# A change to a kernel

A Trainium2 kernel in raw Bass. Each change is traced through the code before it is run; then its result is given, and at the end why.

## The inputs

From the reference program:

~~~python
D_MODEL = 1024
BATCH = 1
SEQ = 512
DEPTH = 1
POOL_WIDTH = D_MODEL // 2
POOL_WINDOWS = (2, 4, 8, 16)
N_POOL_GROUPS = len(POOL_WINDOWS)
POOL_GROUP = POOL_WIDTH // N_POOL_GROUPS
HEAD_DIM = 64
N_HEADS = (D_MODEL // 2) // HEAD_DIM
N_KV = 2
HEADS_PER_KV = N_HEADS // N_KV
Q_WIDTH = N_HEADS * HEAD_DIM
KV_WIDTH = N_KV * HEAD_DIM
CMP_STRIDE = 16
CMP_BLOCK = 2 * CMP_STRIDE
CMP_HIDDEN = 4 * HEAD_DIM
SLC_BLOCK = 64
N_SELECT = 16
WINDOW = 512
Q_BLOCK = SLC_BLOCK
ALIBI_MAX = 8.0
MIX_SIZES = (POOL_WIDTH, Q_WIDTH, KV_WIDTH, KV_WIDTH, KV_WIDTH, KV_WIDTH, KV_WIDTH, KV_WIDTH, 3 * N_HEADS, 2 * D_MODEL)
MIX_IN = sum(MIX_SIZES)
V_SLOTS = (3, 5, 7)
D_FF = 2816
ALPHA = (2.0 * DEPTH) ** 0.25
BETA = (8.0 * DEPTH) ** -0.25
LN_EPS = 1e-5
NEG = -1e30
FORCE = 1e9
kernel_name = 'hybrid_pool_nsa_macaron_block'
~~~

The reference program's inputs, by name, type and shape:

~~~text
x: float32 [1, 512, 1024]
c: float32 [1, 1024]
ln_in_g: float32 [1024]
ln_in_b: float32 [1024]
w_ada: float32 [1, 1024, 9216]
b_ada: float32 [1, 9216]
ffn1_w_in: float32 [1, 1024, 5632]
ffn1_w_out: float32 [1, 2816, 1024]
ln1_g: float32 [1, 1024]
ln1_b: float32 [1, 1024]
w_mix_in: float32 [1, 1024, 3864]
pool_w: float32 [1, 4, 128, 128]
pool_scale: float32 [1, 512]
cmp_pos_k: float32 [1, 32, 64]
cmp_k_w1: float32 [1, 2048, 256]
cmp_k_w2: float32 [1, 256, 64]
cmp_pos_v: float32 [1, 32, 64]
cmp_v_w1: float32 [1, 2048, 256]
cmp_v_w2: float32 [1, 256, 64]
w_branch_a: float32 [1, 512, 1024]
w_branch_b: float32 [1, 512, 1024]
w_mix_out: float32 [1, 1024, 1024]
ln2_g: float32 [1, 1024]
ln2_b: float32 [1, 1024]
ffn2_w_in: float32 [1, 1024, 5632]
ffn2_w_out: float32 [1, 2816, 1024]
ln3_g: float32 [1, 1024]
ln3_b: float32 [1, 1024]
~~~

## The kernel

This version passes the check below. Parts that the changes do not touch are left out, as marked.

~~~python
import math
from contextlib import ExitStack
import numpy as np
import concourse.bass as bass
from concourse import mybir
F32 = mybir.dt.float32
F32R = mybir.dt.float32r
ALU = mybir.AluOpType
ACT = mybir.ActivationFunctionType
AX = mybir.AxisListType
P = 128
D = 1024
T = 512
KT = D // P
TT = T // P
# ... lines 16 to 44 left out
C_BADA, C_LNG, C_LNB, C_PSCALE, C_C = 0, 72, 104, 136, 140
N_COLS = 148
# ... lines 47 to 57 left out
HALF = T // 2
GROUP = 4
LATE = {1: [7], 2: [5, 6, 7]}
GROUP_BANK = {1: [0, 1, 2, 3], 2: [2, 3, 4, 5]}
SUM_BANK = 6
ROW_BANK = {1: [7, 5], 2: [7, 1]}
LOW_BANK = {1: 4, 2: 0}
SUMS_AT, ROWS_AT = ((4, 1), (4, 2)), (13, 5)
Z0 = {1: 0, 2: 7, 3: 12}
# ... lines 67 to 80 stand in the diff
O_X = SBUF_BASE
O_HHI = O_X + 4 * KT * T
O_HLO = O_HHI + 4 * KT * T
O_RAW = O_HLO + 4 * KT * T
O_WHI = O_RAW + 2 * 4096
# ... lines 86 to 89 left out
O_REGION = O_SCR + 4 * 2048
# ... lines 91 to 97 left out
def part(h):
    return slice(HALF * h, HALF * h + HALF)
def low_ready(L, h, k):
    if k in LOW_DVE[h]:
        return "dve", len(LOW_DVE[0] + LOW_DVE[1]) * (L - 1) + len(LOW_DVE[0]) * h + LOW_DVE[h].index(k) + 1
    return "pool", len(LOW_POOL[0] + LOW_POOL[1]) * (L - 1) + len(LOW_POOL[0]) * h + LOW_POOL[h].index(k) + 1
# ... lines 104 to 106 left out
def build(nc, xT, cols, ada_w, ada1, ffn_in, ffn_out, mix_w, pool_w, branch_w, mixout_w,
          w1, w2, pos, ident_in, dist_in, cbias_in, cmask_in, icnt_in, out):
    with ExitStack() as ctx:
        def at(name, shape, offset, dt=F32):
            return nc.alloc_sbuf_tensor_at(name, shape, dt, offset=offset)
        ctx.enter_context(nc.sbuf_tensor("whole", [P, 53200], F32))
        X = at("X", [P, KT, T], O_X)
# ... lines 114 to 122 left out
        hbuf = at("hbuf", [P, KT, T], O_REGION + 20480)
        act_hi = at("act_hi", [P, FT, T], O_REGION, F32R)
        act_lo = at("act_lo", [P, FT, T], O_REGION + FT * 2048, F32R)
        ada_first = [at(f"ada_first{k}", [P, KT, 2 * P], O_REGION + (8192 * k if k < 2 else 20480 + 8192 * k))
                     for k in range(KT)]
        R = O_REGION
# ... lines 129 to 135 stand in the diff
        V = at("V", [P, 2, TT, P], R + 12288)
        vT = at("vT", [P, 2, T], R + 16384)
        w1v = at("w1v", [P, PAIRS, 256], R)
        blocks = at("blocks", [P, 4 * 512 + 1], R + 20480)
        PT = at("PT", [P, 2, 2, PT_LEN], O_ADARAW)
        Pr = at("Pr", [P, 2, 2, P_LEN], R + 20480)
        pads = at("pads", [P, 4, 528], R + 30720)
        hidden = at("hidden", [P, 4, 64], R + 39168)
        cbias = at("cbias", [P, TT, HEADS, N_CMP], R + 40960)
        PcT = at("PcT", [P, GROUPS, T], R + 40960)
        dist = at("dist", [P, T], R + 45056)
        abias = [at("abias0", [P, 2, T], R + 47104), at("abias1", [P, 2, T], R + 16384)]
        Pc = at("Pc", [P, TT, HEADS, CPAD], R + 51200)
        cmask = at("cmask", [P, TT, CPAD], R + 55296)
        G = at("G", [P, TT, 24], R + 55808)
        nmax = at("nmax", [P, 64], R + 56192)
        psumv = at("psumv", [P, 64], R + 56448)
        pscl = at("pscl", [P, 64], R + 56704)
        cst = at("cst", [P, 3, 32], R + 56960)
        pool_hi = at("pool_hi", [P, 4, T], R + 57344, F32R)
        pool_lo = at("pool_lo", [P, 4, T], R + 65536, F32R)
        o_hi = at("o_hi", [P, 4, T], R + 73728, F32R)
        o_lo = at("o_lo", [P, 4, T], R + 81920, F32R)
        w1k = at("w1k", [P, PAIRS, 256], R + 73728)
        tokens = at("tokens", [P, TT, D], O_HHI)
        mixed_hi = at("mixed_hi", [P, KT, T], R, F32R)
        mixed_lo = at("mixed_lo", [P, KT, T], R + 16384, F32R)
        tab = at("tab", [P, 2, 2, T], R + 32768)
        o = O_CONST
        ident = at("ident", [P, P], o)
        ones = at("ones", [P, P], o + 512)
        VC = at("VC", [P, P], o + 1024)
        colv = at("colv", [P, N_COLS], o + 1536)
# ... lines 169 to 175 left out
        st = at("st", [P, 8, TT], o + 4352)
        colp = at("colp", [P, 24], o + 4480)
        inv = at("inv", [P, 4], o + 4576)
        assert o + 4592 <= 229376
        psum = ctx.enter_context(nc.psum_tensor("psum", [P, 8, T], F32))
        def bank(n, w=T):
            return psum[:, n, 0:w]
        def sem(name):
            return ctx.enter_context(nc.semaphore(name))
# ... lines 185 to 187 left out
        x_landed = [sem(f"x_landed{i}") for i in range(4)]
        ident_landed = sem("ident_landed")
# ... lines 190 to 200 left out
        ada_cols = sem("ada_cols")
        ada_taken = sem("ada_taken")
        dve_chain = sem("dve_chain")
        act_chain = sem("act_chain")
        s_added = sem("s_added")
# ... lines 206 to 221 stand in the diff
        first_cols = sem("first_cols")
        first_mod = sem("first_mod")
        last_columns = sem("last_columns")
        sq_last = sem("sq_last")
        q_last = sem("q_last")
# ... lines 227 to 236 left out
        std_done = sem("std_done")
# ... lines 238 to 313 left out
        def _(sp):
# ... lines 315 to 374 left out
            for i in range(4):
                sp.dma_start(X[:, 2 * i:2 * i + 2, :], xT[:, 2 * i:2 * i + 2, :]).then_inc(
# ... lines 377 to 419 left out
            for m in range(KT):
                if m in LAST_ACT:
                    sp.wait_ge(last_act, LAST_ACT.index(m) + 1)
                else:
                    sp.wait_ge(last_dve, m + 1 - sum(a < m for a in LAST_ACT))
                sp.dma_start(out[m, :, :], X[:, m, :]).then_inc(out_stored, 16)
            sp.wait_ge(out_stored, 16 * KT)
        @block.gpsimd
        def _(gp):
            gp.memset(ones[:, :], 1.0).then_inc(memset_done, 1)
            gp.memset(cpad[:, :, :], 0.0).then_inc(memset_done, 1)
            gp.memset(inv[:, 0:2], 0.5 / D)
            gp.memset(inv[:, 2:4], 1.0 / D).then_inc(memset_done, 1)
            def split(p, slot):
                gp.wait_ge(split_hi, p + 1)
                gp.tensor_tensor(w_lo[:, slot, :], raw[:, slot % 2, :], w_hi[:, slot, :].bitcast(F32),
                                 ALU.subtract).then_inc(split_done, 1)
# ... lines 437 to 464 left out
            def low(L, h, m):
                gp.wait_ge(h_hi_done, 8 + 16 * (L - 1) + 8 * h + m + 1)
                gp.tensor_tensor(h_lo[:, m, part(h)], hh[:, m, part(h)], h_hi[:, m, part(h)].bitcast(F32),
                                 ALU.subtract).then_inc(h_low_pool, 1)
            for L, end in ((1, B_MIX), (2, B_FFN2)):
                if L == 1:
                    splits(0, end + 3)
                if L == 2:
# ... lines 473 to 479 left out
                    for u in range(1, NPU):
# ... lines 481 to 483 left out
                        elif u < 7:
                            split(B_BRANCH + u - 3, (B_BRANCH + u - 3) % 4)
# ... lines 486 to 488 left out
                split(end + 3, 3)
# ... lines 490 to 496 left out
        def _(pe):
# ... lines 498 to 509 left out
            def turn_modulation(s, b, taken):
                need(pe, ada_taken, taken)
                for m in range(8):
                    ins = pe.transpose(psum[:, b + m // 4, (m % 4) * P:(m % 4) * P + P],
                                       acc[:, s, m * P:(m + 1) * P], ident[:, :])
# ... lines 515 to 522 left out
                for r in range(KT):
                    q = r % 4
                    ins = pe.matmul(psum[32 * q:32 * q + 32, b, 0:2 * P], cpad[:, r, :],
                                    ada_first[k][:, r, :], start=(r < 4), stop=(r >= 4))
                ins.then_inc(first_rows, 1)
            def first_modulation_cols(k):
# ... lines 529 to 559 stand in the diff
                    for t in tiles:
                        ins = pe.matmul(psum[:, b, col + 2 * t:col + 2 * t + 2], src[:, t * P:(t + 1) * P], inv[:, 2:4],
                                        start=True, stop=True)
                    return ins
                def turn(t, tiles):
                    for m in tiles:
                        ins = pe.transpose(psum[:, 2 * t + m // 4, (m % 4) * P:(m % 4) * P + P],
                                           X[:, m, t * P:(t + 1) * P], ident[:, :])
# ... lines 568 to 571 left out
                columns(7, 0, X[:, KT - 1, :]).then_inc(last_columns, 1)
                for h in range(2):
                    pe.wait_ge(q_last, h + 1)
                    columns(6, 2 * TT, scr[:, 1, :], (2 * h, 2 * h + 1)).then_inc(last_columns, 1)
                for half in range(2):
                    for t in range(TT):
# ... lines 578 to 580 left out
                for m in range(KT):
# ... lines 582 to 585 left out
                    for t in range(TT):
                        ins = pe.transpose(psum[:, 2 * (m % 4) + half, t * P:(t + 1) * P],
                                           tokens[:, t, m * P:(m + 1) * P], ident[:, :])
                    ins.then_inc(turned_back, 1)
            def turned_sums(L, h):
                late = len(LATE[L])
                for i, added in enumerate((sum_half, q_half)):
                    pe.wait_ge(added, ZH0[L] + late * (h + 1))
                    for t in range(2):
                        to = HALF * i + P * t
                        ins = pe.transpose(psum[:, SUM_BANK, to:to + P], scr[:, i, HALF * h + P * t:HALF * h + P * t + P],
                                           ident[:, :])
                ins.then_inc(stats_ready, 1)
            def rows(L, h):
                pe.wait_ge(stats_small, 2 * L + h + 1)
# ... lines 601 to 712 left out
                                    beside(1, 0, k)
                                k += 1
                else:
                    last_norm()
            pe.wait_ge(memset_done, 1)
# ... lines 718 to 729 stand in the diff
            feed_forward(1)
            pidx = {name: B_MIX + i for i, name in enumerate(MIX)}
            def k8_panel(name):
                n = MIX8.index(name)
                if name in ("q1", "q2"):
# ... lines 735 to 757 left out
            for t in range(TT):
                ins = pe.transpose(psum[:, 4, P * t:P * t + P], vT[:, 0, t * P:(t + 1) * P], ident[:, :])
# ... lines 760 to 763 left out
            for kt in range(HID_T):
                ins = pe.transpose(psum[:, 3, P * kt:P * kt + P], scr[:, 0, P * kt:P * kt + P], ident[:, :])
# ... lines 766 to 781 left out
            pe.wait_ge(act_evac, MIX8.index("q3") - 1)
# ... lines 783 to 790 left out
            def score(u, t):
                j, br = PAIR_UNITS[u]
                w = P * (t + 1)
                if u:
                    b = 2 * (t % 2)
                    pe.wait_ge(shifted, 2 * (4 * u + t - 1))
                    if u == 1 and t == 0:
                        pe.wait_ge(act_evac, MIX8.index("vwin") - 1)
                    if u == 1 and t == 1:
                        pe.wait_ge(v_taken, 2)
                else:
                    b = (2, 4, 6, 2)[t]
                    if t == 0:
                        pe.wait_ge(act_evac, MIX8.index("kslc") - 1)
# ... lines 805 to 830 left out
            for g in range(GROUPS):
                pe.wait_ge(act_evac, MIX8.index("vslc") - 1 + g)
# ... lines 833 to 960 left out
        def _(act):
            chain = [0]
            def link(ins):
                chain[0] += 1
                ins.then_inc(act_chain, 1)
                act.wait_ge(act_chain, chain[0])
            def split(p, slot, filled):
                act.wait_ge(raw_landed[slot % 2], 16 * filled)
                need(act, panels_used, p - 3)
                act.activation(w_hi[:, slot, :], raw[:, slot % 2, :], ACT.Copy).then_inc(split_hi, 1)
            todo = [0]
            def split_before(used):
                while todo[0] < min(used + 3, N_PANELS):
                    p = todo[0]
                    split(p, p % 4, loads_of(p))
# ... lines 976 to 979 left out
            def square(L, m):
                act.wait_ge(z_done, Z0[L] + m + 1)
                if m >= 2:
                    act.wait_ge(q_added, QA0[L] + max(m - 2, 1))
                act.activation(scr[:, 2 + m % 2, :], X[:, m, :], ACT.Square).then_inc(sq_done, 1)
            def first_row(k):
                act.wait_ge(first_rows, k + 1)
# ... lines 987 to 996 stand in the diff
                    act.activation(hbuf[:, m, :], X[:, m, :], ACT.Identity,
                                   bias=mod[:, 1, m:m + 1], scale=mod[:, 0, m:m + 1]).then_inc(h_made, 1)
                def make_hi(m):
                    act.wait_ge(h_made, m)
                    act.activation(h_hi[:, m, :], hbuf[:, m, :], ACT.Copy).then_inc(h_hi_done, 1)
                act.wait_ge(scaled, 1)
                act.activation(scr[:, 2, :], bank(2), ACT.Copy).then_inc(rows_copied, 1)
# ... lines 1004 to 1010 left out
                act.activation(scr[:, 3, :], bank(3), ACT.Copy).then_inc(rows_copied, 1)
                todo[0] = 1
                for m in range(KT):
                    for p in FIRST_SPLITS[m]:
                        split(p, p % 4, loads_of(p))
# ... lines 1016 to 1024 left out
            def scale_x(L, m):
                act.wait_ge(xhat_done, (8, 24, 40)[L] if L else m + 1)
                act.activation(X[:, m, :], X[:, m, :], ACT.Identity,
                               bias=mod[:, 3, m:m + 1], scale=mod[:, 2, m:m + 1]).then_inc(x_scaled, 1)
            def square_half(L, i, h):
# ... lines 1030 to 1034 left out
                to = psum[:, ROW_BANK[L][h], 0:HALF] if m == KT - 1 else scr[:, 2 + m % 2, part(h)]
                act.activation(to, X[:, m, part(h)], ACT.Square).then_inc(sq_half, 1)
            def norm_halves(L):
                p0 = (B_MIX, B_FFN2)[L - 1]
                late = len(LATE[L])
                def root(h):
                    act.wait_ge(var_done, 2 * L + h)
                    act.activation(psum[:, ROW_BANK[L][h], 10:12], psum[:, ROW_BANK[L][h], 8:10],
                                   ACT.Sqrt).then_inc(std_done, 1)
# ... lines 1044 to 1047 left out
                def make(h, m):
# ... lines 1049 to 1053 left out
                    act.activation(h_hi[:, m, part(h)], to, ACT.Copy).then_inc(h_hi_done, 1)
# ... lines 1055 to 1092 left out
            def last_norm():
                act.wait_ge(z_done, Z0[3] + 8)
                act.wait_ge(q_added, QA0[3] + 6)
                for h in range(2):
                    act.activation(scr[:, 3, part(h)], X[:, KT - 1, part(h)], ACT.Square).then_inc(sq_last, 1)
                act.wait_ge(var_done, 6)
                act.activation(st[:, 4, :], st[:, 3, :], ACT.Sqrt).then_inc(std_done, 1)
                act.wait_ge(shift_made, 1)
                for half in range(2):
                    for t in TOKEN_ACT:
                        act.wait_ge(tokens_turned, 4 * half + t + 1)
                        act.activation(tokens[:, t, 512 * half:512 * half + 512], bank(2 * t + half), ACT.Identity,
                                       bias=st[:, 7, t:t + 1], scale=st[:, 5, t:t + 1]).then_inc(tokens_act, 1)
# ... lines 1106 to 1110 left out
            def feed_forward(n):
                base, cb = in_base(n), chunk_base(n)
                def chunk(it, c2, b=None):
                    c = 2 * it + c2
                    if not (isinstance(c, int) and c == 0):
                        act.wait_ge(hidden_made, cb + c)
                        act.activation(act_hi[:, c - 1, :] if isinstance(c, int) else
                                       act_hi[:, bass.ds(c - 1, 1), :].rearrange("p o t -> p (o t)"),
                                       scr[:, 1 - c2, :], ACT.Copy).then_inc(act_hi_done, 1)
                    if b is None:
                        split(base + 2 * c + 3, (2 * c2 + 3) % 4, late_loads(base, 1) + c + 1)
# ... lines 1122 to 1125 left out
                    if b is None:
                        split(base + 2 * c + 4, 2 * c2, late_loads(base, 0) + c + 2)
# ... lines 1128 to 1144 left out
                split(p, p % 4, loads_of(p))
                act.wait_ge(panels_used, base + 7)
                chunk(1, 1, 6)
                split(p + 1, (p + 1) % 4, loads_of(p + 1))
# ... lines 1149 to 1151 left out
                todo[0] = base + IN_PANELS + 3
                act.wait_ge(hidden_made, cb + FT)
                act.activation(act_hi[:, FT - 1, :], scr[:, (FT - 1) % 2, :], ACT.Copy).then_inc(act_hi_done, 1)
            act.dma_start(colv[:, :], cols[:, :]).then_inc(cols_landed, 16)
            act.dma_start(ident[:, :], ident_in[:, :]).then_inc(ident_landed, 16)
# ... lines 1157 to 1165 stand in the diff
            for m in range(LATE[1][0]):
                split_before(B_FFN1 + IN_PANELS + 3 * m + 3)
                square(1, m)
            split_before(B_MIX - 2)
            norm_halves(1)
            def taken(name):
                return B_MIX + MIX.index(name) + 1
            def take_u(g):
                act.activation(pads[:, g % 2, 16:528], bank(2 + g), ACT.Copy).then_inc(act_evac, 1)
            def pool_high(g):
                act.wait_ge(pool_delta, g + 2)
                act.activation(pool_hi[:, g, :], pads[:, 2 + g % 2, 16:528], ACT.Copy).then_inc(pool_hi_done, 1)
            def take_q(j):
                wait_used(taken(f"q{j}"))
                act.activation(qT[:, j, :], bank(MIX_BANK[f"q{j}"]), ACT.Copy, scale=HEAD ** -0.5).then_inc(act_evac, 1)
# ... lines 1181 to 1199 left out
            act.activation(sq, hb, ACT.Square).then_inc(cmp_sq, 1)
# ... lines 1201 to 1205 left out
            def take_k(br, name):
                wait_used(taken(name))
                act.activation(kT[:, br, :], bank(MIX_BANK[name]), ACT.Copy).then_inc(act_evac, 1)
# ... lines 1209 to 1221 left out
            def take_turned(u, i):
# ... lines 1223 to 1229 left out
                act.activation(dst, src, ACT.Copy).then_inc(turned_act, 1)
            def take_heads(j):
                act.wait_ge(o_made, 2 * j + 2)
                act.activation(o_hi[:, j, :], bank(O_BANK), ACT.Copy).then_inc(o_hi_done, 1)
            for t in range(TT):
                exps(0, t)
            def take_v(v, name):
                act.wait_ge(panels_used, taken(name))
                act.activation(vT[:, v, :], bank(MIX_BANK[name]), ACT.Copy).then_inc(act_evac, 1)
            split_before(taken("vslc"))
            take_v(0, "vslc")
            for g in range(4):
                act.wait_ge(pool_mixed, g + 1) if g < 3 else act.wait_ge(panels_used, taken("poolw"))
                act.activation(pool_hi[:, g, :], bank(4 + g), ACT.Copy,
                               scale=colv[:, C_PSCALE + g:C_PSCALE + g + 1]).then_inc(poolout_hi, 1)
            split_before(B_BRANCH - 1)
            take_v(1, "vwin")
            for g in range(GROUPS):
                if g == 0:
                    act.wait_ge(v_turned, 1)
                    act.activation(V[:, 0, :, :].rearrange("p t c -> p (t c)"), bank(2), ACT.Copy).then_inc(v_taken, 1)
                act.wait_ge(cmp_PT, g + 1)
                act.activation(PcT[:, g, :], bank(4 + g), ACT.Copy).then_inc(cmp_PT_taken, 1)
# ... lines 1253 to 1270 left out
            for m in range(KT):
# ... lines 1272 to 1280 left out
                act.activation(mixed_hi[:, m, :], tab[:, m % 2, 0, :], ACT.Copy).then_inc(br_hi, 1)
# ... lines 1282 to 1295 left out
        def _(dve):
            chain = [0]
            def link(ins):
                chain[0] += 1
                ins.then_inc(dve_chain, 1)
                dve.wait_ge(dve_chain, chain[0])
            summed = [0]
            def sums(L, m):
# ... lines 1304 to 1309 left out
                a = X[:, 0, :] if m == 1 else scr[:, 0, :]
                dve.tensor_tensor(scr[:, 0, :], a, X[:, m, :], ALU.add).then_inc(s_added, 1)
            def squares(L, m):
                dve.wait_ge(sq_done, Q0[L] + m + 1)
# ... lines 1314 to 1316 left out
                dve.tensor_tensor(scr[:, 1, :], a, scr[:, 2 + m % 2, :], ALU.add).then_inc(q_added, 1)
            def modulation(b, chunk):
                for i in range(2):
                    ins = dve.tensor_reduce(colp[:, 4 * i:4 * i + 4],
                                            bank(b + i).rearrange("p (m c) -> p m c", c=P), AX.X, ALU.add)
                link(ins)
                dve.tensor_tensor(ada[:, 8 * chunk:8 * chunk + 8], colp[:, 0:8],
                                  colv[:, C_BADA + 8 * chunk:C_BADA + 8 * chunk + 8],
                                  ALU.add).then_inc(ada_taken, 1)
            def norm_columns(L):
                g = colv[:, C_LNG + 8 * L:C_LNG + 8 * L + 8]
                b = colv[:, C_LNB + 8 * L:C_LNB + 8 * L + 8]
                if L < 3:
                    sh = ada[:, 24 * L:24 * L + 8]
                    sc = ada[:, 24 * L + 8:24 * L + 16]
                    link(dve.tensor_scalar(mod[:, 5, :], sc, 1.0, None, ALU.add))
                    dve.scalar_tensor_tensor(mod[:, 0, :], mod[:, 5, :], -0.5, g, ALU.mult, ALU.mult)
                    link(dve.tensor_tensor(mod[:, 1, :], mod[:, 5, :], b, ALU.mult))
                    dve.tensor_scalar(mod[:, 2, :], g, -0.5 * ALPHA, None, ALU.mult)
                    dve.tensor_scalar(mod[:, 3, :], b, ALPHA, None, ALU.mult)
                    dve.tensor_tensor(mod[:, 1, :], mod[:, 1, :], sh, ALU.add).then_inc(mod_ready, 1)
                else:
# ... lines 1339 to 1350 stand in the diff
                link(dve.tensor_tensor(stats[:, 28:32], stats[:, 20:24], st[:, 6, :], ALU.mult))
                link(dve.tensor_tensor(stats[:, 32:36], stats[:, 28:32], st[:, 6, :], ALU.mult))
                dve.scalar_tensor_tensor(st[:, 5, :], stats[:, 32:36], 3.0, st[:, 6, :], ALU.subtract,
                                         ALU.mult).then_inc(stats_small, 1)
            def last_norm():
                dve.wait_ge(stats_ready, 5)
                link(dve.tensor_copy(st[:, 1, :], psum[:, 6, 0:2 * TT:2]))
                for h in range(2):
                    dve.wait_ge(sq_last, h + 1)
                    dve.tensor_tensor(scr[:, 1, part(h)], scr[:, 1, part(h)], scr[:, 3, part(h)],
                                      ALU.add).then_inc(q_last, 1)
                dve.wait_ge(last_columns, 1)
                dve.tensor_tensor(st[:, 0, :], st[:, 1, :], psum[:, 7, 0:2 * TT:2], ALU.add).then_inc(stats_small, 1)
                dve.wait_ge(stats_small, 2 * 3 + 1)
                link(dve.tensor_tensor(st[:, 2, :], st[:, 0, :], st[:, 0, :], ALU.mult))
                dve.wait_ge(last_columns, 3)
                link(dve.tensor_tensor(st[:, 3, :], psum[:, 6, 2 * TT:4 * TT:2], st[:, 2, :], ALU.subtract))
                dve.tensor_scalar(st[:, 3, :], st[:, 3, :], 0.0, EPS, ALU.max, ALU.add).then_inc(var_done, 1)
                dve.wait_ge(std_done, 6)
                link(dve.reciprocal(st[:, 5, :], st[:, 4, :]))
                link(dve.tensor_tensor(st[:, 6, :], st[:, 5, :], st[:, 5, :], ALU.mult))
                link(dve.tensor_tensor(st[:, 6, :], st[:, 6, :], st[:, 3, :], ALU.mult))
                dve.scalar_tensor_tensor(st[:, 5, :], st[:, 6, :], 3.0, st[:, 5, :], ALU.subtract,
                                         ALU.mult).then_inc(stats_small, 1)
            def late_bank(L, i, h):
                return 5 - h if L == 1 else (LATE[L][i] + h) % 2
            def late_part(L, i):
# ... lines 1378 to 1381 left out
                dve.tensor_tensor(scr[:, 0, :], scr[:, 0, :], X[:, m, :], ALU.add).then_inc(s_added, 1)
            def late_tile(L, i, h):
# ... lines 1384 to 1391 left out
                dve.scalar_tensor_tensor(X[:, m, part(h)], psum[:, late_bank(L, i, h), part(h)], mod[:, 4, m:m + 1],
                                         X[:, m, part(h)], ALU.mult, ALU.add).then_inc(z_half, 1)
            def late_sum(L, i, h):
# ... lines 1395 to 1397 left out
                dve.scalar_tensor_tensor(scr[:, 0, part(h)], psum[:, late_bank(L, i, h), part(h)], mod[:, 4, m:m + 1],
                                         scr[:, 0, part(h)], ALU.mult, ALU.add).then_inc(sum_half, 1)
            def late_square(L, i, h):
# ... lines 1401 to 1408 left out
                dve.tensor_tensor(scr[:, 1, part(h)], src, scr[:, 1, part(h)], ALU.add).then_inc(q_half, 1)
            def variance(L, h):
                ts = slice(2 * h, 2 * h + 2)
                stats = psum[:, ROW_BANK[L][h], 0:16]
# ... lines 1413 to 1420 left out
                dve.tensor_scalar(stats[:, 8:10], stats[:, 6:8], 0.0, EPS, ALU.max, ALU.add).then_inc(var_done, 1)
            def factor(L, h):
                ts = slice(2 * h, 2 * h + 2)
                stats = psum[:, ROW_BANK[L][h], 0:16]
                dve.wait_ge(std_done, 2 * L + h)
# ... lines 1426 to 1428 left out
                dve.scalar_tensor_tensor(st[:, 6, ts], stats[:, 14:16], 3.0, st[:, 5, ts], ALU.subtract,
                                         ALU.mult).then_inc(stats_small, 1)
            def normalize(L, h, m):
# ... lines 1432 to 1434 left out
                dve.tensor_tensor(X[:, m, part(h)], X[:, m, part(h)], psum[:, b, 0:HALF], ALU.subtract).then_inc(scaled, 1)
                dve.wait_ge(scaled, n)
                dve.tensor_tensor(X[:, m, part(h)], X[:, m, part(h)], psum[:, b, HALF:], ALU.mult).then_inc(xhat_done, 1)
# ... lines 1438 to 1442 left out
            def low(L, h, k):
                dve.wait_ge(h_hi_done, 8 + 16 * (L - 1) + 8 * h + k + 1)
                src = psum[:, SUM_BANK if k == 0 and h == 0 else LOW_BANK[L], 0:HALF]
                dve.tensor_tensor(h_lo[:, k, part(h)], src, h_hi[:, k, part(h)].bitcast(F32),
                                  ALU.subtract).then_inc(h_low_dve, 1)
# ... lines 1448 to 1494 left out
            def last_tokens():
                dve.wait_ge(stats_small, 2 * 3 + 2)
# ... lines 1497 to 1505 left out
                for m in range(KT):
                    if m not in LAST_ACT:
                        dve.wait_ge(turned_back, m + 1)
                        dve.tensor_scalar(X[:, m, :], bank(2 * (m % 4) + m // 4), mod[:, 2, m:m + 1],
                                          mod[:, 3, m:m + 1], ALU.mult, ALU.add).then_inc(last_dve, 1)
            def ada_unit(phase, step, q):
# ... lines 1512 to 1520 left out
                else:
                    dve.wait_ge(ada_used, u - N_ADA[phase] + 1)
                    dve.scalar_tensor_tensor(a, ada_raw[:, q % 3, :], sc, a, ALU.mult, ALU.add).then_inc(ada_used, 1)
            def feed_forward(n):
                base, cb = in_base(n), chunk_base(n)
                def lo(c, b):
# ... lines 1527 to 1532 left out
                    dve.tensor_tensor(lo_, scr[:, b, :], hi.bitcast(F32), ALU.subtract).then_inc(act_split, 1)
                def chunk(it, c2, with_ada, b=None):
# ... lines 1535 to 1538 left out
                    b0 = 2 * c2 if b is None else b
                    dve.scalar_tensor_tensor(scr[:, c2, :], scr[:, c2, :], 1.0, bank(b0),
                                             ALU.add, ALU.mult).then_inc(gated, 1)
# ... lines 1542 to 1549 left out
                    dve.tensor_tensor(scr[:, c2, :], scr[:, c2, :], bank(b0 + 1), ALU.mult).then_inc(hidden_made, 1)
# ... lines 1551 to 1564 left out
            def residual(L, gate_chunk, factor, used):
# ... lines 1566 to 1569 left out
                for m in range(tiles):
# ... lines 1571 to 1583 left out
                    dve.wait_ge(panels_used, used(m))
                    dve.wait_ge(x_scaled, 8 * (L - 1) + m + 1)
                    dve.scalar_tensor_tensor(X[:, m, :], bank(y_bank + m % 2), mod[:, 4, m:m + 1], X[:, m, :],
                                             ALU.mult, ALU.add).then_inc(z_done, 1)
                    sums(L, m)
                    if L < 3 and 1 <= m <= len(LATE[L]):
# ... lines 1590 to 1617 stand in the diff
                                         ALU.add, ALU.mult)
                dve.scalar_tensor_tensor(mod[:, 1, k:k + 1], shift_, colv[:, C_BADA + k:C_BADA + k + 1],
                                         mod[:, 5, k:k + 1], ALU.add, ALU.add).then_inc(first_mod, 1)
            def first_low(L, k):
                dve.wait_ge(h_hi_done, 8 * L + k + 1)
                dve.tensor_tensor(h_lo[:, k, :], hbuf[:, k, :], h_hi[:, k, :].bitcast(F32),
                                  ALU.subtract).then_inc(h_split, 1)
            def first_tile(m):
# ... lines 1626 to 1629 left out
                dve.tensor_tensor(X[:, m, :], X[:, m, :], scr[:, 2, :] if m else bank(2),
                                  ALU.subtract).then_inc(scaled, 1)
                if m == 0:
# ... lines 1633 to 1636 left out
                    for h in range(2):
                        dve.scalar_tensor_tensor(psum[:, 4 + h, part(h)], X[:, 0, part(h)], mod[:, 0, 0:1],
                                                 psum[:, 3, part(h)], ALU.mult, ALU.mult).then_inc(h0_made, 1)
                    for h in range(2):
                        dve.wait_ge(h_hi_done if h else h0_hi, 1)
                        ins = dve.scalar_tensor_tensor(h_lo[:, 0, part(h)], psum[:, 4 + h, part(h)], mod[:, 1, 0:1],
                                                       h_hi[:, 0, part(h)].bitcast(F32), ALU.add, ALU.subtract)
                    ins.then_inc(h_split, 1)
                dve.wait_ge(scaled, m + 1)
                dve.tensor_tensor(X[:, m, :], X[:, m, :], scr[:, 3, :] if m else bank(3),
# ... lines 1647 to 1686 left out
            for g, w in enumerate(WINDOWS):
# ... lines 1688 to 1704 left out
                dve.tensor_tensor(s[:, 16:32], head, u[:, 16:32], ALU.subtract).then_inc(pool_delta, 1)
                if g >= 1:
                    dve.wait_ge(pool_hi_done, g)
                    dve.tensor_tensor(pool_lo[:, g - 1, :], pads[:, 2 + (g - 1) % 2, 16:528],
                                      pool_hi[:, g - 1, :].bitcast(F32), ALU.subtract).then_inc(pool_split, 1)
            dve.wait_ge(pool_hi_done, 4)
            dve.tensor_tensor(pool_lo[:, 3, :], pads[:, 3, 16:528],
                              pool_hi[:, 3, :].bitcast(F32), ALU.subtract).then_inc(pool_split, 1)
# ... lines 1713 to 1719 left out
            dve.scalar_tensor_tensor(scr[:, 0, 0:256], sq, 1.0, hb, ALU.add, ALU.mult).then_inc(cmp_act, 1)
# ... lines 1721 to 1733 left out
            dve.tensor_scalar(G[:, :, :], gt, 0.5, 0.5, ALU.mult, ALU.add).then_inc(gates_taken, 1)
# ... lines 1735 to 1747 left out
            dve.tensor_tensor(Pm, Pm, over_blocks(cst[:, 0, :]), ALU.subtract).then_inc(cmp_shifted, 1)
# ... lines 1749 to 1786 left out
            def take_heads(j):
                dve.wait_ge(o_hi_done, j + 1)
                dve.tensor_tensor(o_lo[:, j, :], bank(O_BANK), o_hi[:, j, :].bitcast(F32),
                                  ALU.subtract).then_inc(o_split, 1)
# ... lines 1791 to 1803 left out
            for g in range(4):
                dve.wait_ge(poolout_hi, g + 1)
                dve.scalar_tensor_tensor(pool_lo[:, g, :], bank(4 + g), colv[:, C_PSCALE + g:C_PSCALE + g + 1],
                                         pool_hi[:, g, :].bitcast(F32), ALU.mult, ALU.subtract).then_inc(poolout_split, 1)
# ... lines 1808 to 1831 left out
            def mixed_lo_part(m):
                dve.wait_ge(br_hi, m + 1)
                dve.tensor_tensor(mixed_lo[:, m, :], tab[:, m % 2, 0, :], mixed_hi[:, m, :].bitcast(F32),
                                  ALU.subtract).then_inc(br_split, 1)
            for m in range(KT):
# ... lines 1837 to 1840 left out
                for q in range(2):
                    dve.wait_ge(br_tanh, 2 * m + q + 1)
                    dve.scalar_tensor_tensor(tab[:, m % 2, q, :], tab[:, m % 2, q, :], 1.0, bank(b + 2 + q),
                                             ALU.add, ALU.mult).then_inc(br_gated, 1)
                dve.wait_ge(br_gated, 2 * m + 2)
                dve.tensor_tensor(tab[:, m % 2, 0, :], tab[:, m % 2, 0, :], tab[:, m % 2, 1, :],
                                  ALU.add).then_inc(br_mixed, 1)
# ... lines 1848 to 1874 left out
def _mixer_columns():
    q0, kv0, g0 = 512, 1024, 1792
    br0 = g0 + 24
    at = {f"u{g}": np.arange(P) + P * g for g in range(4)}
# ... lines 1879 to 1881 left out
        at[n] = np.arange(P) + kv0 + P * i
# ... lines 1883 to 1921 left out
    ins = {}
    for name in arrays:
        arrays[name] = np.ascontiguousarray(arrays[name])
        ins[name] = nc.dram_tensor(f"in_{name}", arrays[name].shape, F32, kind="ExternalInput").ap()
# ... lines 1926 to 1931 left out
~~~

## The check

Each version is built for the chip and then run in the instruction-level simulator with its race detector on. The run must end, and the outputs must be finite and agree with the reference within bounds. A version can fail by a data race, a semaphore race, a deadlock, NaN or inf, wrong values, a read of memory that it has not written, or a refusal by the build. The simulator fills memory that was never written with NaN and refuses most reads of bytes that still belong to an earlier tile.

## Change 1, to the kernel above

~~~diff
--- before.py
+++ after.py
@@ -67,14 +67,16 @@
 ZH0 = {1: 0, 2: 2}
 S0 = {1: 0, 2: 7, 3: 14}
 QA0 = {1: 0, 2: 6, 3: 10}
-Q0 = {1: 4, 2: 11, 3: 16}
+Q0 = {1: 0, 2: 7, 3: 12}
 LOW_DVE = [[0, 5], [0]]
 LOW_POOL = [[k for k in range(KT) if k not in LOW_DVE[h]] for h in range(2)]
 FIRST_LOADS = [("a", 0), ("p", 0), ("a", 1), ("p", 1), ("a", 2), ("a", 3), ("p", 2), ("a", 4), ("a", 5), ("p", 3),
                ("a", 6), ("a", 7), ("p", 4), ("p", 5), ("p", 6)]
 FIRST_SPLITS = [[1], [2], [3], [4], [], [5], [6], []]
 AHEAD = 2
-WARM, WARM_AGAIN = 10, 5
+WARM, WARM_SUMS, WARM_AGAIN = 10, 2, 5
+SQ_ACT = [2, 4, 6]
+SQ_DVE = [m for m in range(KT) if m not in SQ_ACT]
 TOKEN_ACT = [1, 3]
 LAST_ACT = [0, 2, 4, 6]
 SBUF_BASE = 16512
@@ -129,7 +131,6 @@
         cpad = at("cpad", [P, KT, 32], R + 86016)
         arow = at("arow", [P, KT, 2 * P], O_ACC)
         sqsum = at("sqsum", [P, T], R + 16384)
-        pick = at("pick", [P, 2], R + 89088)
         first_b = at("first_b", [P, 8], R + 89600)
         qT = at("qT", [P, 4, T], R)
         kT = at("kT", [P, 2, T], R + 8192)
@@ -206,16 +207,17 @@
         q_added = sem("q_added")
         sq_done = sem("sq_done")
         x_squared = sem("x_squared")
+        x_squared_act = sem("x_squared_act")
         h0_made = sem("h0_made")
         h0_hi = sem("h0_hi")
         stats_ready = sem("stats_ready")
         stats_small = sem("stats_small")
         rows_ready = sem("rows_ready")
         rows_copied = sem("rows_copied")
-        pick_made = sem("pick_made")
         cpad_made = sem("cpad_made")
         x_summed = sem("x_summed")
         x_sums_taken = sem("x_sums_taken")
+        x_sums_act = sem("x_sums_act")
         x_stats = sem("x_stats")
         first_rows = sem("first_rows")
         first_rows_taken = sem("first_rows_taken")
@@ -529,31 +531,36 @@
                 b = 6 + k % 2
                 pe.wait_ge(first_rows_taken, k + 1)
                 for i in range(2):
-                    ins = pe.matmul(psum[:, b, 2 * P + 2 * i:2 * P + 2 * i + 2], arow[:, k, P * i:P * i + P],
-                                    ones[:, 0:2], start=True, stop=True)
+                    ins = pe.transpose(psum[:, b, 2 * P + P * i:3 * P + P * i], arow[:, k, P * i:P * i + P],
+                                       ident[:, :])
                 ins.then_inc(first_cols, 1)
             def first_norm():
+                part_of = inv[:, 2:3].broadcast_to([P, 32])
+                pe.wait_ge(memset_done, 3)
                 for m in range(KT):
                     if m % 2 == 0:
                         pe.wait_ge(x_landed[m // 2], 16)
                     q = 32 * (m % 2)
-                    pe.matmul(psum[q:q + 32, 0, :], ones[:, 0:32], X[:, m, :], start=(m < 2), stop=(m >= 6))
-                    pe.wait_ge(x_squared if m % 2 else sq_done, m // 2 + 1)
-                    ins = pe.matmul(psum[64 + q:96 + q, 0, :], ones[:, 0:32], hbuf[:, m, :],
+                    pe.matmul(psum[q:q + 32, 0, :], part_of, X[:, m, :], start=(m < 2), stop=(m >= 6))
+                    if m in SQ_ACT:
+                        pe.wait_ge(x_squared_act, SQ_ACT.index(m) + 1)
+                    else:
+                        pe.wait_ge(x_squared, SQ_DVE.index(m) + 1)
+                    ins = pe.matmul(psum[64 + q:96 + q, 0, :], part_of, hbuf[:, m, :],
                                     start=(m < 2), stop=(m >= 6))
                 ins.then_inc(x_summed, 1)
             def first_norm_columns():
-                pe.wait_ge(pick_made, 5)
-                pe.wait_ge(x_sums_taken, 1)
+                pe.wait_ge(ident_landed, 16)
                 for t in range(TT):
-                    ins = pe.matmul(psum[:, 1, 2 * t:2 * t + 2], sqsum[:, t * P:(t + 1) * P], pick[:, :],
-                                    start=True, stop=True)
+                    if t % 2 == 0:
+                        pe.wait_ge(x_sums_act if t else x_sums_taken, 1)
+                    ins = pe.transpose(psum[:, 1, t * P:(t + 1) * P], sqsum[:, t * P:(t + 1) * P], ident[:, :])
                 ins.then_inc(x_stats, 1)
             def first_norm_row(i):
                 pe.wait_ge(stats_small, i + 1)
                 for t in range(TT):
-                    ins = pe.matmul(psum[:, 2 + i, t * P:(t + 1) * P], st[:, (0, 5)[i], t:t + 1].broadcast_to([P, P]),
-                                    ident[:, :], start=True, stop=True)
+                    ins = pe.transpose(psum[:, 2 + i, t * P:(t + 1) * P],
+                                       st[:, (0, 5)[i], t:t + 1].broadcast_to([P, P]), ident[:, :])
                 ins.then_inc(rows_ready, 1)
             def last_norm():
                 def columns(b, col, src, tiles=range(TT)):
@@ -718,12 +725,13 @@
             for i in range(WARM):
                 pe.matmul(psum[:, 7, 0:P], ones[:, :], ones[:, :], start=True, stop=True)
             first_norm()
+            for i in range(WARM_SUMS):
+                pe.matmul(psum[:, 7, 0:P], ones[:, :], ones[:, :], start=True, stop=True)
             first_norm_columns()
+            first_norm_row(0)
             first_modulation_rows(0)
-            pe.wait_ge(ident_landed, 16)
-            first_norm_row(0)
+            first_norm_row(1)
             first_modulation_cols(0)
-            first_norm_row(1)
             first_modulation_rows(1)
             for i in range(WARM_AGAIN):
                 pe.matmul(psum[:, 1, 0:P], ones[:, :], ones[:, :], start=True, stop=True)
@@ -987,10 +995,13 @@
                 act.activation(arow[:, k, :], psum[:, 6 + k % 2, 0:2 * P],
                                ACT.Copy).then_inc(first_rows_taken, 1)
             def norm():
+                act.wait_ge(x_summed, 1)
+                act.activation(sqsum[:, HALF:], psum[:, 0, HALF:], ACT.Copy).then_inc(x_sums_act, 1)
                 act.wait_ge(var_done, 1)
-                act.activation(psum[:, 1, 24:28], psum[:, 1, 20:24], ACT.Sqrt).then_inc(std_done, 1)
+                act.activation(psum[:, 4, HALF + 24:HALF + 28], psum[:, 4, HALF + 20:HALF + 24],
+                               ACT.Sqrt).then_inc(std_done, 1)
+                split(0, 0, 1)
                 first_row(0)
-                split(0, 0, 1)
                 def make_h(m):
                     act.wait_ge(xhat_done, m + 1)
                     act.wait_ge(first_mod, m + 1)
@@ -1157,9 +1168,9 @@
             act.wait_ge(cols_landed, 16)
             act.activation(cact[:, :], colv[:, C_C:C_C + 8], ACT.Tanh, scale=0.5).then_inc(c_tanh, 1)
             act.preload_act_table(ACT.Sqrt)
-            for m in range(0, KT, 2):
+            for m in SQ_ACT:
                 act.wait_ge(x_landed[m // 2], 16)
-                act.activation(hbuf[:, m, :], X[:, m, :], ACT.Square).then_inc(sq_done, 1)
+                act.activation(hbuf[:, m, :], X[:, m, :], ACT.Square).then_inc(x_squared_act, 1)
             norm()
             feed_forward(1)
             act.preload_act_table(ACT.Sqrt)
@@ -1339,12 +1350,13 @@
                     dve.tensor_scalar(mod[:, 2, :], g, -0.5, None, ALU.mult)
                     dve.tensor_scalar(mod[:, 3, :], b, 1.0, None, ALU.mult).then_inc(mod_ready, 1)
             def first_norm():
-                stats = psum[:, 1, :]
+                stats = psum[:, 4, HALF:]
                 dve.wait_ge(x_stats, 1)
-                dve.tensor_copy(st[:, 0, :], stats[:, 0:2 * TT:2]).then_inc(stats_small, 1)
+                dve.tensor_reduce(st[:, 0:2, :], bank(1).rearrange("p (t i u c) -> p i t u c", i=2, u=2, c=32)[:, :, :, :, 0],
+                                  AX.X, ALU.add).then_inc(stats_small, 1)
                 dve.wait_ge(stats_small, 1)
-                link(dve.tensor_tensor(st[:, 2, :], stats[:, 0:2 * TT:2], st[:, 0, :], ALU.mult))
-                link(dve.tensor_tensor(stats[:, 16:20], stats[:, 1:2 * TT:2], st[:, 2, :], ALU.subtract))
+                link(dve.tensor_tensor(st[:, 2, :], st[:, 0, :], st[:, 0, :], ALU.mult))
+                link(dve.tensor_tensor(stats[:, 16:20], st[:, 1, :], st[:, 2, :], ALU.subtract))
                 dve.tensor_scalar(stats[:, 20:24], stats[:, 16:20], 0.0, EPS, ALU.max, ALU.add).then_inc(var_done, 1)
                 dve.wait_ge(std_done, 1)
                 link(dve.reciprocal(st[:, 6, :], stats[:, 24:28]))
@@ -1590,28 +1602,32 @@
                         late_part(L, m - 1)
                 if L < 3:
                     squares(L, tiles - 1)
-            dve.memset(pick[:, :], 0.0).then_inc(pick_made, 1)
-            dve.wait_ge(pick_made, 1)
-            for q in range(4):
-                dve.memset(pick[32 * q:32 * q + 1, q // 2:q // 2 + 1], 1.0 / D).then_inc(pick_made, 1)
+            g0, b0 = colv[:, C_LNG:C_LNG + 8], colv[:, C_LNB:C_LNB + 8]
+            def x_square(m):
+                dve.wait_ge(x_landed[m // 2], 16)
+                dve.tensor_tensor(hbuf[:, m, :], X[:, m, :], X[:, m, :], ALU.mult).then_inc(x_squared, 1)
+            x_square(0)
+            x_square(1)
             dve.wait_ge(c_tanh, 1)
             link(dve.scalar_tensor_tensor(cact[:, :], cact[:, :], 1.0, colv[:, C_C:C_C + 8], ALU.add, ALU.mult))
             link(dve.tensor_scalar(cact[:, :], cact[:, :], 0.5, None, ALU.mult))
             dve.wait_ge(memset_done, 2)
             dve.tensor_copy(cpad[:, :, 0:1], cact[:, :].rearrange("p (r o) -> p r o", o=1)).then_inc(cpad_made, 1)
-            g0, b0 = colv[:, C_LNG:C_LNG + 8], colv[:, C_LNB:C_LNB + 8]
+            x_square(3)
+            x_square(5)
             link(dve.tensor_scalar(first_b[:, :], colv[:, C_BADA + 8:C_BADA + 16], 1.0, None, ALU.add))
             link(dve.tensor_scalar(mod[:, 4, :], g0, -0.5, None, ALU.mult))
             dve.tensor_scalar(mod[:, 2, :], g0, -0.5 * ALPHA, None, ALU.mult)
             dve.tensor_scalar(mod[:, 3, :], b0, ALPHA, None, ALU.mult).then_inc(mod_ready, 1)
-            for m in range(1, KT, 2):
-                dve.wait_ge(x_landed[m // 2], 16)
-                dve.tensor_tensor(hbuf[:, m, :], X[:, m, :], X[:, m, :], ALU.mult).then_inc(x_squared, 1)
+            x_square(7)
             dve.wait_ge(x_summed, 1)
-            dve.tensor_copy(sqsum[:, :], bank(0)).then_inc(x_sums_taken, 1)
+            dve.tensor_copy(sqsum[:, 0:HALF], psum[:, 0, 0:HALF]).then_inc(x_sums_taken, 1)
             def first_columns(k):
                 dve.wait_ge(first_cols, k + 1)
-                shift_, scale_ = psum[:, 6 + k % 2, 2 * P:2 * P + 1], psum[:, 6 + k % 2, 2 * P + 2:2 * P + 3]
+                pair = psum[:, 6 + k % 2, 0:2]
+                link(dve.tensor_reduce(pair, psum[:, 6 + k % 2, 2 * P:].rearrange("p (i q c) -> p i q c", i=2, c=32)
+                                       [:, :, :, 0], AX.X, ALU.add))
+                shift_, scale_ = pair[:, 0:1], pair[:, 1:2]
                 link(dve.scalar_tensor_tensor(mod[:, 5, k:k + 1], scale_, first_b[:, k:k + 1], b0[:, k:k + 1],
                                               ALU.add, ALU.mult))
                 dve.scalar_tensor_tensor(mod[:, 0, k:k + 1], scale_, first_b[:, k:k + 1], mod[:, 4, k:k + 1],
~~~

### Trace

1. Hunks in order.
- Constants: `Q0` drops by 4; `WARM_SUMS = 2`; `SQ_ACT = [2, 4, 6]`, `SQ_DVE = [0, 1, 3, 5, 7]`.
- `pick` is removed; `x_squared_act` and `x_sums_act` are added, `pick_made` is removed.
- PE `first_modulation_cols`: two transposes of `arow` into bank 6/7, columns 256:512.
- PE `first_norm`: stationary operand `part_of` from `inv[:, 2:3]`, new waits, bank 0.
- PE `first_norm_columns`: transposes of `sqsum` into all of bank 1. `first_norm_row`: transposes into banks 2, 3.
- PE order: two more warm matmuls into bank 7; rows and modulation reordered.
- ACT `norm`: copies `psum[:, 0, HALF:]` into `sqsum`; Sqrt moves to bank 4; `split(0, 0, 1)` goes ahead of `first_row(0)`.
- ACT squares only tiles 2, 4, 6.
- DVE `first_norm`: reduce out of bank 1; `stats` in bank 4 upper half.
- DVE start: squares 0, 1, 3, 5, 7; copies only `psum[:, 0, 0:HALF]`; `first_columns` reduces into `psum[:, 6 + k % 2, 0:2]`.

2. Counts of `sq_done`. The old ACT loop added 4 before layer 1; the new one adds none. `Q0` goes from 4, 11, 16 to 0, 7, 12, each 4 lower. `squares` waits `Q0[L] + m + 1`, so the count agrees.

3. Square waits on PE. For m = 0, 1, 3, 5, 7 the wait on `x_squared` is 1, 2, 3, 4, 5, and DVE issues `x_square` in the order 0, 1, 3, 5, 7. For m = 2, 4, 6 the wait on `x_squared_act` is 1, 2, 3. Each semaphore has a single incrementing engine. Every square waits on `x_landed[m // 2]`. All eight `hbuf` tiles have a writer before PE reads them.

4. `part_of`. `inv[:, 2:4]` is set by the memset that carries the third `memset_done` increment, and PE waits `memset_done` at 3. That is the same instruction, so the read is ordered. A broadcast stationary operand has step 0 on the free dimension and dim 0 untouched. Bank 0 quadrants 0 and 1 take even and odd partial means; quadrants 2 and 3 take partial mean squares. `start=(m < 2)` opens each quadrant once. All 128 partitions are written.

5. Who reads bank 0 after `x_summed`? Two engines now do.
- DVE: `dve.wait_ge(x_summed, 1)`, then `dve.tensor_copy(sqsum[:, 0:HALF], psum[:, 0, 0:HALF])`.
- ACT: `act.wait_ge(x_summed, 1)`, then `act.activation(sqsum[:, HALF:], psum[:, 0, HALF:], ACT.Copy)`.
Both are released by the single increment on the last matmul of `first_norm`. Both cover partitions 0 to 127, columns 0:256 and 256:512 of one 512-column bank.

6. Does any printed line order the two copies? `x_sums_taken` and `x_sums_act` are waited on only by PE in `first_norm_columns`. Ahead of its copy ACT has waited on `cols_landed`, `x_landed` and `x_summed`; none follows the DVE copy. Ahead of its copy DVE has waited on `x_landed`, `c_tanh`, `memset_done`, its own chain and `x_summed`; `c_tanh` comes long before the ACT copy. ACT's last square (tile 6) and DVE's last square (tile 7) both finish before `x_summed`, since PE waits for them. Both engines therefore stand idle at the same wait and start together. The Trainium skill, page "PSUM — Partial Sum Buffer", states that two different engines on one bank and quadrant at once raise a collision error, a ScalarE read against a VectorE read included, and disjoint columns included; colliding readers get wrong data. This is an unordered bank conflict on all four quadrants of bank 0. The old code had one reader, `bank(0)` on DVE.

7. Bank 1 transposes. t = 0 waits `x_sums_taken`, and t = 0, 1 read `sqsum` columns 0:256. t = 2 waits `x_sums_act`, and t = 2, 3 read 256:512. `ident_landed` is waited first, ahead of every use of `ident` in this section. fp32 in and fp32 out. After the transpose column `128 t + r` holds `sqsum` row r. The view `(t i u c)` with c = 0 picks columns 0, 32, 64, 96 of each block; summing over u gives mean at i = 0 and mean square at i = 1. The output `st[:, 0:2, :]` has shape [128, 2, 4], matching `p i t`. DVE waits `x_stats`.

8. `st[:, 1, :]` is written by that reduce and read after `dve.wait_ge(stats_small, 1)`. Variance is `st[1] - st[0]^2`, as before. In bank 4, DVE writes `stats[:, 20:24]` then increments `var_done`; ACT Sqrt waits on it, at columns `HALF + 20:HALF + 24` in and `HALF + 24:HALF + 28` out; DVE waits `std_done` before reading `stats[:, 24:28]`. The two engines alternate. `first_tile(0)` writes bank 4 columns 0:256 later on DVE, after `std_done`. PE's first write of bank 4 is in lines left out.

9. Warm matmuls and order. `WARM_SUMS` writes bank 7 while nothing reads it; `first_modulation_rows(1)` follows on PE. `WARM_AGAIN` overwrites bank 1, whose last reader is now the reduce, and PE has waited `stats_small` at 1 in `first_norm_row(0)`. On progress: `first_norm_row(1)` needs `stats_small` at 2, which needs Sqrt, which stands ahead of `split(0, 0, 1)` and `first_row(0)` on ACT. `first_modulation_cols(0)` needs `first_row(0)`, which needs `first_rows` at 1, issued earlier on PE, and `raw_landed` from a DMA. No cycle shows in the printed lines.

10. Modulation columns. `arow[:, k, :]` holds partial rows on partitions 0, 32, 64, 96. The view `(i q c)` over columns 256:512 is 2 × 4 × 32, and c = 0 picks those four; the sum over q replaces the matmul with `ones`. The new write `pair` at columns 0:2 overlays the rows ACT copied. ACT's copy increments `first_rows_taken`, PE waits on it and increments `first_cols`, DVE waits on that: ordered. The reads of `shift_` and `scale_` follow a `link`. The wait that holds back rows k + 2 from the same bank is in lines 515 to 522, left out.

11. Removed block. `pick` took with it only `pick_made` waits. `g0` and `b0` are views; their first use follows `c_tanh`, which follows `cols_landed`.

12. Weighing. Counts, indices and values close in steps 2 to 4 and 7 to 11. The one fault is in steps 5 and 6: ACT and DVE read PSUM bank 0 on the same quadrants, released by the same increment, with nothing between them. It is unordered on every schedule and arises in the first norm, ahead of any later effect on values. The forecast is a data race in the form of a PSUM bank conflict on bank 0.

Verdict before the run: it fails with a data race (chance of passing: 17 in 100).

### Result

The version failed with a data race.

~~~text
PsumBankConflict: PSUM bank conflict (core 0): Activation READ(psum) and the earlier DVE READ(psum) both use PSUM bank 0, partitions 0-31, and nothing orders them: the earlier instruction is DVE instruction #13 and engine Activation is only synchronized with DVE instructions through #12.
Prior Instruction I-6902 : DVE TensorCopy wait:S[x_summed]>=1 out=[dt.float32@sqsum_72_set:[[512, 128], [1, 256]]] in=[dt.float32@psum_set:[[4096, 128], [1, 256]]]  update:S[x_sums_taken]++1
Current Instruction I-5682 : ACT Activation wait:S[x_summed]>=1 out=[dt.float32@sqsum_72_set+256:[[512, 128], [1, 256]]] in=[dt.float32@psum_set+256:[[4096, 128], [1, 256]], 0, 1, 0] func=ActivationFunctionType.Copy  update:S[x_sums_act]++1
~~~

## Trying a fix

Steps 5 and 6 found this fault: the message's `I-6902`, the DVE TensorCopy updating `x_sums_taken`, and `I-5682`, the Activation updating `x_sums_act`, meet in bank 0, partitions 0-31. The repair can order the pair; a wait on `x_sums_taken` ahead of the ACT copy does so and keeps both halves.

~~~diff
--- before.py
+++ after.py
@@ -997,4 +997,5 @@
             def norm():
                 act.wait_ge(x_summed, 1)
+                act.wait_ge(x_sums_taken, 1)
                 act.activation(sqsum[:, HALF:], psum[:, 0, HALF:], ACT.Copy).then_inc(x_sums_act, 1)
                 act.wait_ge(var_done, 1)
~~~

`x_sums_taken` rises when the DVE copy completes, so the ACT read of bank 0 now follows it. No cycle arises: the DVE copy needs only `x_summed` and earlier events, and PE waits on `x_sums_taken` before `x_sums_act` anyway. No count or address moves. What remains is a fault hidden by this one, likely only around banks 4, 6 and 7, whose later waits stand partly in left-out lines; the printed ones agree. Chance of passing: 87 in 100.

The patched version passed the check.

The pass confirms that ordering the two reads of bank 0 was enough in the simulator; the patched version was not run on a chip. The added wait cures the fault. It gives up the overlap of the two copies, which one bank cannot allow on the same quadrants, but keeps the split: PE can still transpose the first half while ACT copies the second. The doubt about left-out lines around banks 4, 6 and 7 brought no failure.

## Why change 1 failed

The rule comes from the Trainium skill, page "PSUM — Partial Sum Buffer": two engines may not touch one bank and quadrant at once, even read against read on disjoint columns. The fault would also matter on a chip: that page reports a collision error and wrong data for colliding readers.

In the kernel before the change DVE alone read `bank(0)` after `x_summed`, so the copy had no second reader to be ordered with.

The trace in hindsight. Steps 5 and 6 decided it. Step 6 says "Both engines therefore stand idle at the same wait", which holds: `x_square(7)` on DVE and the square of tile 6 on ACT are the last instructions before the wait, and PE waits for both squares before the matmul that raises `x_summed`. The finding needs only the missing order. Step 8 (PE's first write of bank 4) and step 10 (reuse of banks 6 and 7) rested on left-out lines; the patched version keeps that code and passes, which settles both for the simulator only.

To carry over. When the evacuation of a PSUM tile is split between ScalarE and VectorE, check that the two parts lie in different banks or quadrants, or that semaphores order one part after the other, directly or through another engine; disjoint columns of one bank and quadrant still collide, reads included.
